# A change to a kernel

A Trainium2 kernel in raw Bass. Each change is traced through the code before it is run; then its result is given, and at the end why.

## The inputs

From the reference program:

~~~python
D_MODEL = 1024
BATCH = 1
SEQ = 256
DEPTH = 2
CHUNK = 64
SB_BLOCK = 128
EPS = 1e-6
GLA_HEADS = 4
GLA_HEAD_K = 64
GLA_HEAD_V = 128
GLA_DK = GLA_HEADS * GLA_HEAD_K
GLA_DV = GLA_HEADS * GLA_HEAD_V
GLA_GATE_RANK = 16
GLA_GATE_NORMALIZER = 16.0
SB_HEADS = 8
SB_HEAD_DIM = 64
SB_D = SB_HEADS * SB_HEAD_DIM
MIX_WIDTH = GLA_DV + SB_D
IN_WIDTH = 2 * GLA_DK + 2 * GLA_DV + GLA_GATE_RANK + 3 * SB_D
CONV_WIDTH = 31
D_FF = -(-8 * D_MODEL // (3 * 256)) * 256
N_EVEN = (DEPTH + 1) // 2
N_ODD = DEPTH // 2
DEPTH_2 = 1
RET_HEADS = 4
RET_QK_DIM = 256
RET_V_DIM = 256
RET_QK = RET_HEADS * RET_QK_DIM
RET_V = RET_HEADS * RET_V_DIM
POOL_WINDOWS = (2, 4, 8, 16)
POOL_GROUPS = 4
POOL_GROUP_DIM = 256
POOL_WIDTH = POOL_GROUPS * POOL_GROUP_DIM
N_BRANCH = 2
IN_WIDTH_2 = 2 * RET_QK + 2 * RET_V + POOL_WIDTH + N_BRANCH * D_MODEL
D_FF_2 = 2816
ROPE_BASE = 10000.0
NORM_EPS = 1e-6
FFN_RES_WEIGHT = 0.5
_drawn_inputs = setup_inputs
def setup_inputs(seed=0):
    out = dict(first_inputs(seed))
    for name, value in second_inputs(seed + 1).items():
        if name != "x":
            out[name + "_2"] = value
    return out
def setup_inputs(seed=0):
    import zlib
    import numpy as np
    out = dict(_drawn_inputs(seed))
    spreads = {}
    factors = {'hy_sb_q_norm': 4.607,
     'hy_sb_k_norm': 5.044,
     'cv_b_pw1': 5.343,
     'cv_ln_b': 5.667,
     'cv_b_pw2': 3.514,
     'norm_ffn1_2': 8.0,
     'norm_mix_2': 5.706,
     'gate_bias_2': 8.0,
     'pool_scale_2': 25.351,
     'norm_ffn2_2': 29.088,
     'norm_final_2': 8.269}
    for name, (base, spread) in spreads.items():
        noise = np.random.default_rng([zlib.crc32(name.encode()), seed]).standard_normal(out[name].shape)
        drawn = base * np.exp(spread * noise) if base else spread * noise
        out[name] = __import__('jax').numpy.asarray(drawn.astype(out[name].dtype))
    for name, factor in factors.items():
        out[name] = (out[name] * factor).astype(out[name].dtype)
    return out
~~~

## The kernel

This version passes the check below. Parts that the changes do not touch are left out, as marked.

~~~python
from contextlib import ExitStack
import concourse.bass as bass
from concourse import mybir
P = 128
D = 1024
T = 256
FC = 11
FAST = 8
UC = 2048
R = 4
S = 4
F32 = mybir.dt.float32
# ... lines 13 to 16 left out
EPS = 1e-6
# ... lines 18 to 21 left out
PARW = 83
# ... lines 23 to 35 left out
    def up(self, name, *key, by=1):
        n = self.made[name] = self.made.get(name, 0) + by
        if key:
            assert self.counting or self.value[name, key] == n
            self.value[name, key] = n
        return self.sem(name), by
    def at(self, name, *key):
        name, key = self.same.get((name, key), (name, key))
        if self.counting:
            return self.sem(name), self.value.get((name, key), 1)
        return self.sem(name), self.value[name, key]
# ... lines 47 to 52 left out
        self.s, self.of, self.before = signals, {}, {}
# ... lines 54 to 56 left out
    def take(self, b, *key):
        self.of[key], self.before[key] = b, self.uses[b]
        self.uses[b] += 1
        return b
# ... lines 61 to 63 left out
    def room(self, *key):
        return self.s.sem(f"empty{self.of[key]}"), self.before[key]
    def full(self, *key):
        return self.s.up(f"full{self.of[key]}", *key)
    def filled(self, *key):
        return self.s.at(f"full{self.of[key]}", *key)
    def empty(self, *key):
        name = f"empty{self.of[key]}"
        self.s.value[name, key] = self.before[key] + 1
        return self.s.sem(name), 1
# ... lines 74 to 77 left out
        self.engine, self.met = engine, {}
    def wait_ge(self, sem, value):
        if self.met.get(sem.name, 0) < value:
            self.met[sem.name] = value
            self.engine.wait_ge(sem, value)
# ... lines 83 to 87 left out
def build(nc, xin, wst, wg, wg2, cst, par, brow, cosin, rmask, pmat, dft, w_dw, b_dw, out):
    NU = wst.shape[0]
    assert NU == sum(UNITS.values())
    with ExitStack() as ctx:
        def sb(name, shape, dt=F32):
            return ctx.enter_context(nc.sbuf_tensor(name, shape, dt))
        sig = Signals(nc, ctx)
        banks = Banks(sig)
        raw = sb("raw", [P, R, UC])
        whi = sb("whi", [P, S, UC], F32R)
        wlo = sb("wlo", [P, S, UC], F32R)
        xh = sb("xh", [P, 8, T], F32R)
        xl = sb("xl", [P, 8, T], F32R)
        yh = sb("yh", [P, 8, T], F32R)
        yl = sb("yl", [P, 8, T], F32R)
        h = sb("h", [P, 2, D])
        kc = sb("kc", [P, NKW])
        pr = sb("pr", [P, PARW])
        st = sb("st", [P, 96])
        sil = sb("sil", [P, 2, T])
        hid = sb("hid", [P, 2, T])
        AR = sb("AR", [P, 14080])
# ... lines 110 to 112 left out
        ps = [ctx.enter_context(nc.psum_tensor(f"ps{i}", [P, 512], F32)) for i in range(8)]
# ... lines 114 to 117 left out
        rstd, ss = st[:, 0:2], st[:, 2:4]
        junk = AR[:, 13056:14080]
# ... lines 120 to 137 left out
        def tcols(t):
            return slice(P * t, P * t + P)
# ... lines 140 to 142 left out
        U, n = {}, 0
# ... lines 144 to 164 left out
        def hi_piece(e, q, v, n, k):
            q.wait_ge(*sig.at(f"raw{v}_{k}", v, k))
            s, cols = piece(v, n, k)
            e.copy(whi[:, s, cols], raw[:, s, cols]).then_inc(*sig.up("hi_piece", v, k))
        def lo_piece(e, q, v, n, k):
            s, cols = piece(v, n, k)
            q.wait_ge(*sig.at("hi_piece", v, k))
            e.tensor_tensor(wlo[:, s, cols], raw[:, s, cols], whi[:, s, cols].bitcast(F32),
                            ALU.subtract).then_inc(*sig.up("lo_piece", v, k))
            if k == n - 1:
                sig.alias("lo", (v,), "lo_piece", (v, k))
        def lo_quarter(e, q, v, k, ready="hi"):
            q.wait_ge(*sig.at(ready, v))
            if v >= S:
                q.wait_ge(*sig.at("used", v - S))
            cols = slice(UC // 4 * k, UC // 4 * k + UC // 4)
            e.scalar_tensor_tensor(out=wlo[:, v % S, cols], in0=raw[:, v % R, cols], scalar=1.0,
                                   in1=whi[:, v % S, cols].bitcast(F32), op0=ALU.mult,
                                   op1=ALU.subtract).then_inc(*sig.up("lo", v) if k == 3 else sig.up("lo_quarter", v, k))
        def hi_half(e, q, v, k):
            q.wait_ge(*sig.at("raw%d" % (v % R), v))
            if v in fast_units:
                q.wait_ge(*sig.at("mixed", v, 1))
            if v >= S:
                q.wait_ge(*sig.at("used", v - S))
            cols = slice(UC // 2 * k, UC // 2 * k + UC // 2)
            e.copy(whi[:, v % S, cols], raw[:, v % R, cols]).then_inc(*sig.up("hi", v) if k else sig.up("hi_half", v))
        def mm3(e, o, ah, al, bh, bl, start, stop, skip=False):
            e.matmul(o, ah, bh, start=start, stop=False, skip_group_check=skip)
            e.matmul(o, ah, bl, start=False, stop=False, skip_group_check=skip)
            return e.matmul(o, al, bh, start=False, stop=stop, skip_group_check=skip)
        def mm(e, o, a, b, start=True, stop=True, skip=False):
            return e.matmul(o, a, b, start=start, stop=stop, skip_group_check=skip)
        def tr(e, o, i):
            return e.transpose(o, i, ident[0:i.shape[0], 0:i.shape[0]])
        def h_at(stage, t, half):
            if stage is None:
                return sig.at("x0%d" % half if t == 0 else "x1", 0)
            if stage == "bp2":
                return sig.at("h_bias", t, half)
            return banks.emptied("acc", stage, t, half)
        def turn_x(e, q, name, after, t, half, src=None, to="x", ready=None):
            b = banks.take_turn(to, name, t, half)
            q.wait_ge(*banks.room(to, name, t, half))
            q.wait_ge(*(ready or h_at(after, t, half)))
# ... lines 210 to 213 left out
            last.then_inc(*banks.full(to, name, t, half))
        def quarter(e, q, key, u, t, j, b, lh, ll, ready):
            if j == 0:
                banks.take(b, key, t)
                q.wait_ge(*banks.room(key, t))
            q.wait_ge(*ready(t, j))
            for k in range(4):
                q.wait_ge(*(sig.at("lo_piece", u + j, k if u + j == 0 else k // 2) if u + j < 2 else lo_at(u + j)))
                kk = 4 * j + k
                s = (u + j) % S
                last = mm3(e, ps[b][:, :], lh[:, kk, tcols(t)], ll[:, kk, tcols(t)], whi[:, s, 512 * k:512 * k + 512],
                           wlo[:, s, 512 * k:512 * k + 512], kk == 0, kk == 7)
            if j == 1:
                last.then_inc(*banks.full(key, t))
                if t == 1:
                    sig.alias("used", (u + 1,), f"full{b}", (key, t))
            elif t == 1:
                last.then_inc(*sig.up("used", u))
        def x_of(name):
            return lambda t, j: banks.emptied("x", name, t, j)
        def chunk(e, q, key, u, ready, bank=(4, 5), lh=xh, ll=xl):
# ... lines 235 to 252 stand in the diff
                    sig.alias("used", (u,), f"full{acc[1]}", ("acc", stage, t, 1))
            elif t == 1:
                end.then_inc(*sig.up("used", u))
        ACC = ((0, 1), (2, 3))
        def norm_act(e, q, name, after, t, x_free=None):
            for half in range(2):
                norm_half_act(e, q, name, t, half, x_free)
            norm_square(e, q, name, after, t)
        def norm_half_act(e, q, name, t, half, x_free=None):
            q.wait_ge(*banks.filled("x", name, t, half))
            if x_free:
                q.wait_ge(*x_free)
            b = banks.of["x", name, t, half]
            for i in range(4):
                k = 4 * half + i
                last = e.activation(xh[:, k, tcols(t)], ps[b][:, 128 * i:128 * i + 128], ACT.Copy, bias=0.0,
                                    scale=parm(name, k))
            last.then_inc(*sig.up("xh", name, t, half))
        def norm_square(e, q, name, after, t):
            for half in range(2):
                q.wait_ge(*h_at(after, t, half))
            if "sumsq" in sig.made:
                q.wait_ge(*sig.last("sumsq"))
            e.activation(junk, h[:, t, :], ACT.Square, bias=0.0, scale=1.0,
                         accum_out=ss[:, t:t + 1]).then_inc(*sig.up("sumsq", name, t))
        def norm_half_dve(e, q, name, t, half):
            q.wait_ge(*sig.at("xh", name, t, half))
            b = banks.of["x", name, t, half]
            for i in range(4):
                k = 4 * half + i
                last = e.scalar_tensor_tensor(out=xl[:, k, tcols(t)], in0=ps[b][:, 128 * i:128 * i + 128],
                                              scalar=parm(name, k), in1=xh[:, k, tcols(t)].bitcast(F32), op0=ALU.mult,
                                              op1=ALU.subtract)
            last.then_inc(*banks.empty("x", name, t, half))
        def norm_var(e, q, name, t):
            q.wait_ge(*sig.at("sumsq", name, t))
            e.tensor_scalar(rstd[:, t:t + 1], ss[:, t:t + 1], 1.0 / D, EPS, ALU.mult,
                            ALU.add).then_inc(*sig.up("var", name, t))
        def norm_dve(e, q, name, t):
            for half in range(2):
                norm_half_dve(e, q, name, t, half)
            norm_var(e, q, name, t)
        def root(e, q, x, n, out_name, *key):
            e.tensor_tensor(x, x, nhalf[:, 0:n], ALU.pow).then_inc(*sig.up(out_name, *key))
        def norm_pool(e, q, name, t):
            q.wait_ge(*sig.at("var", name, t))
            root(e, q, rstd[:, t:t + 1], 1, "rstd", name, t)
        def residual(e, q, stage, before, t, acc, combined=None):
            q.wait_ge(*banks.filled("acc", stage, t, 1))
            for half in range(2):
                cols = slice(512 * half, 512 * half + 512)
                q.wait_ge(*(sig.at("combined", combined, t, half) if combined else h_at(before, t, half)))
                e.tensor_tensor(h[:, t, cols], ps[acc[half]][:, :], h[:, t, cols], ALU.add).then_inc(*banks.empty("acc", stage, t, half))
        def split_turned_act(e, q, to, name, t, half, dh, gain=None, y_free=None):
# ... lines 307 to 313 left out
            else:
                for i in range(4):
                    a = e.activation(dh[:, 4 * half + i, tcols(t)], ps[b][:, 128 * i:128 * i + 128], ACT.Copy, bias=0.0,
                                     scale=gain)
            a.then_inc(*sig.up("turned_hi", to, name, t, half))
        def split_turned_dve(e, q, to, name, t, half, dh, dl, gain=None):
# ... lines 320 to 331 left out
        FF = {"ffn0": ("ff0", 1.0, "hy", "mix1", "mix0"), "ffn1": ("ff1", 1.0, "cv", "n1", "mix1"),
              "n1": ("ffa", 0.5, "ffn1", "nm", "ffn1"), "n2": ("ffb", 0.5, "ret", None, "ret")}
        mix = ar(6144, 3, 512)
# ... lines 335 to 341 left out
        def ff_down(u0, j):
            return u0 + 4 + 3 * j if j < FC - 3 else u0 + 30 + j - (FC - 3)
# ... lines 344 to 354 left out
        def tensor_fast(e, q, f, u, j, products):
            s = u % S
            b11, t1, b21, b22 = (slice(512 * k, 512 * k + 512) for k in range(4))
# ... lines 358 to 378 left out
        def tensor_ffn(e, q, f):
            units, weight, before, following, _ = FF[f]
# ... lines 381 to 423 left out
        def scalar_gate_ffn(e, q, f, j, t):
# ... lines 425 to 429 left out
            e.activation(sil[:, t, :], ps[banks.of[key, t]][:, 0:256], ACT.Silu, bias=0.0,
                         scale=rstd[:, t:t + 1]).then_inc(*sig.up("sil", f, j, t))
        def scalar_hidden(e, q, f, j):
            q.wait_ge(*banks.filled("hid", f, j))
            q.wait_ge(*sig.at("used", ff_down(U[FF[f][0]], FAST - 2 if j < FAST + 2 else FAST - 1)))
            k0 = 2 * (j % 4)
            e.activation(yh[:, k0:k0 + 2, :], halves(banks.of["hid", f, j]), ACT.Copy, bias=0.0,
                         scale=1.0).then_inc(*sig.up("yh", f, j))
        def scalar_turned(e, q, f, j):
# ... lines 439 to 445 left out
            e.activation(turned, ps[banks.of["hid", f, j]][:, :].rearrange("p (k c) -> p k c", k=4), ACT.Copy, bias=0.0,
                         scale=1.0).then_inc(*banks.empty("hid", f, j))
# ... lines 448 to 461 left out
        def scalar_ffn(e, q, f):
            units, weight, before, following, _ = FF[f]
# ... lines 464 to 489 left out
            q.wait_ge(*sig.at("mixed_lo", ff_down(u0, FAST - 1)))
            e.activation(fastw[0], ps[FAST_BANK[0]][:, :], ACT.Copy, bias=0.0, scale=1.0).then_inc(*banks.empty("fast", f, 0))
# ... lines 492 to 515 left out
        def vector_gate_ffn(e, q, f, j, t):
            key = f"{f}_in{j}"
            weight = FF[f][1]
            scale = rstd[:, t:t + 1]
            q.wait_ge(*sig.at("rstd", f, t))
            if weight != 1.0:
                scale = st[:, 92 + t:93 + t]
                if j == 0:
                    e.tensor_scalar(scale, rstd[:, t:t + 1], weight, None, ALU.mult).then_inc(*sig.up("scale", f, t))
                q.wait_ge(*sig.at("scale", f, t))
# ... lines 526 to 532 left out
        def vector_hidden(e, q, f, j):
            k0 = 2 * (j % 4)
# ... lines 535 to 541 left out
                            ALU.subtract).then_inc(*sig.up("turned_lo", f, j))
        def vector_sums(e, q, f, j):
            q.wait_ge(*sig.at("sums_hi", f, j))
            e.tensor_tensor(yfl[:, j % 2, 4:8, :], sums[:, :, :], yfh[:, j % 2, 4:8, :].bitcast(F32),
                            ALU.subtract).then_inc(*sig.up("sums_lo", f, j))
# ... lines 547 to 553 stand in the diff
                q.wait_ge(*sig.at("mixed_lo", v - 3))
            else:
                q.wait_ge(*sig.at("y_free", FF[f][4]))
# ... lines 557 to 562 stand in the diff
            e.tensor_tensor(t4, t2, b21, ALU.subtract).then_inc(*sig.up("mixed", v, 3))
        def vector_mixed(e, q, f, j):
            v = ff_down(U[FF[f][0]], j)
            q.wait_ge(*sig.at("mixed_hi", v))
            e.tensor_tensor(mixl, mix, mixh.bitcast(F32), ALU.subtract).then_inc(*sig.up("mixed_lo", v))
        def vector_combine(e, q, f, steps):
            before = FF[f][2]
# ... lines 570 to 572 left out
            def part(t, half):
                q.wait_ge(*h_at(before, t, half))
                q.wait_ge(*banks.filled("x", f, t, half))
                q.wait_ge(*sig.at("sumsq", f, t))
                return h[:, t, 512 * half:512 * half + 512]
            for step in steps:
                if step == 0:
                    q.wait_ge(*banks.filled("fast", f, 1))
                    o = part(0, 0)
                    e.tensor_tensor(o, product(1), o, ALU.add).then_inc(*banks.empty("fast", f, 1))
                if step == 1:
# ... lines 584 to 586 left out
                    e.tensor_tensor(o, o, c0, ALU.add).then_inc(*sig.up("combined", f, 0, 0))
                    q.wait_ge(*sig.at("combined", f, 0, 0))
                    q.wait_ge(*banks.filled("fast", f, 5))
                    e.tensor_tensor(c0, product(5), c0, ALU.add).then_inc(*banks.empty("fast", f, 5))
                    q.wait_ge(*banks.emptied("fast", f, 5))
                    q.wait_ge(*banks.filled("fast", f, 6))
                    e.tensor_tensor(c1, product(6), c0, ALU.add).then_inc(*banks.empty("fast", f, 6))
                if step == 2:
                    q.wait_ge(*banks.emptied("fast", f, 6))
                    q.wait_ge(*banks.filled("fast", f, 4))
                    e.tensor_tensor(c0, product(4), c0, ALU.add).then_inc(*sig.up("v"))
                    o = part(1, 0)
                    e.tensor_tensor(o, o, c1, ALU.add).then_inc(*sig.up("v"))
                    o = part(1, 1)
                    e.tensor_tensor(o, o, c1, ALU.add).then_inc(*sig.up("v"))
                    q.wait_ge(*sig.last("v"))
                    o = part(0, 1)
                    e.tensor_tensor(o, o, c0, ALU.add).then_inc(*sig.up("v"))
# ... lines 605 to 609 left out
                    e.tensor_tensor(o, product(4), o, ALU.add).then_inc(*banks.empty("fast", f, 4))
                    sig.alias("combined", (f, 1, 1), f"empty{FAST_BANK[4]}", ("fast", f, 4))
                    q.wait_ge(*sig.last("v"))
                    q.wait_ge(*banks.filled("fast", f, 2))
                    o = part(0, 1)
                    e.tensor_tensor(o, product(2), o, ALU.add).then_inc(*banks.empty("fast", f, 2))
                    sig.alias("combined", (f, 0, 1), f"empty{FAST_BANK[2]}", ("fast", f, 2))
        def vector_ffn(e, q, f):
            units, weight, before, following, _ = FF[f]
# ... lines 619 to 624 stand in the diff
            for k in range(4):
                lo_quarter(e, q, u0 + 4, k, "hi_half" if k < 2 else "hi")
# ... lines 627 to 636 stand in the diff
                lo(e, q, d)
                vector_turned(e, q, f, j - 1)
                lo(e, q, d + 1)
                vector_gate_ffn(e, q, f, j, 0)
                vector_sums(e, q, f, j - 1)
# ... lines 642 to 647 stand in the diff
                lo_quarter(e, q, d + 2, 2)
                lo_quarter(e, q, d + 2, 3)
            vector_hidden(e, q, f, FAST)
            vector_combine(e, q, f, (0,))
# ... lines 652 to 666 left out
            vector_gate_ffn(e, q, f, FC - 1, 1)
            lo(e, q, u0 + 33)
            vector_hidden(e, q, f, FC - 1)
            lo(e, q, u0 + 34)
# ... lines 671 to 677 stand in the diff
            a21, a11, a12, a22 = (turned[:, k, :] for k in range(4))
            s1, s2, s3, s4 = (sums[:, k, :] for k in range(4))
            for j in range(FAST):
                q.wait_ge(*banks.emptied("hid", f, j))
# ... lines 682 to 684 left out
                e.tensor_tensor(s1, a21, a22, ALU.add).then_inc(*sig.up("sum1", f, j))
# ... lines 686 to 715 left out
        def tensor_heads(e, q, name, t):
            b = banks.take_turn("turned", name, t)
            q.wait_ge(*banks.room("turned", name, t))
            q.wait_ge(*sig.at("heads", name, t))
            for i in range(4):
                last = tr(e, ps[b][:, P * i:P * i + P], HEADS[name][1][:, t, P * i:P * i + P])
            last.then_inc(*banks.full("turned", name, t))
        def scalar_heads(e, q, name, t):
            q.wait_ge(*banks.filled(name, t))
            q.wait_ge(*sig.at("rstd", "mix0", t))
            if name == "sk":
                q.wait_ge(*sig.at("heads", "sq", t))
            e.activation(sqn[:, t, :], ps[4 + t][:, :], ACT.Copy, bias=0.0,
                         scale=rstd[:, t:t + 1]).then_inc(*banks.empty(name, t))
        def vector_heads(e, q, name, t):
# ... lines 731 to 735 left out
            e.tensor_reduce(s8, tp.rearrange("p (h d) -> p h d", h=8), AXX, ALU.add).then_inc(*sig.up("v"))
            q.wait_ge(*sig.last("v"))
            e.tensor_scalar(s8, s8, 1.0 / 64, EPS, ALU.mult, ALU.add).then_inc(*sig.up("heads_var", name, t))
# ... lines 739 to 746 left out
        def scalar_heads_turned(e, q, name, t):
# ... lines 748 to 750 left out
            e.activation(HEADS[name][0][:, :, tcols(t)],
                         ps[banks.of["turned", name, t]][:, :].rearrange("p (k c) -> p k c", k=4), ACT.Copy, bias=0.0,
                         scale=gq8 if name == "sq" else parm("gk")).then_inc(*banks.empty("turned", name, t))
        def scalar_plain(e, q, name, t):
            q.wait_ge(*banks.filled(name, t))
            e.activation(PLAIN[name][:, t, :], ps[4 + t][:, :], ACT.Copy, bias=0.0,
                         scale=rstd[:, t:t + 1]).then_inc(*banks.empty(name, t))
# ... lines 758 to 814 left out
        def scalar_decays(e, q):
# ... lines 816 to 819 left out
            e.activation(st[:, 24:32], ps[banks.of["decay",]][:, 0:8], ACT.Exp, bias=0.0,
                         scale=1.0 / 16).then_inc(*banks.empty("decay"))
# ... lines 822 to 891 left out
        def scalar_z_values(e, q, g):
            q.wait_ge(*banks.filled("sb", g))
            e.activation(yh[:, 4 + 2 * g:6 + 2 * g, :], halves(2 + g), ACT.Copy, bias=0.0,
                         scale=1.0).then_inc(*sig.up("sb_hi", g))
# ... lines 896 to 910 left out
        def scalar_turn_q(e, q):
            q.wait_ge(*banks.filled("gqT"))
            e.activation(gqT, ps[banks.of["gqT",]][:, :].rearrange("p (j c) -> p j c", j=2), ACT.Copy, bias=0.0,
                         scale=0.125).then_inc(*banks.empty("gqT"))
# ... lines 915 to 920 left out
        def tensor_state(e, q, n):
# ... lines 922 to 930 left out
            last.then_inc(*banks.full("update", n))
# ... lines 932 to 953 left out
        def tensor_queried(e, q, n):
# ... lines 955 to 957 left out
            q.wait_ge(*banks.room("queried", n))
# ... lines 959 to 962 left out
            last.then_inc(*banks.full("queried", n))
        def scalar_queried(e, q, n):
# ... lines 965 to 967 left out
            e.activation(mixn[rows, t, 0:512], ps[banks.of["queried", n]][rows, :], ACT.Copy, bias=0.0,
                         scale=1.0).then_inc(*banks.empty("queried", n))
        def vector_gla_norm(e, q, t):
# ... lines 971 to 979 left out
            e.tensor_reduce(s4, tp.rearrange("p (h d) -> p h d", h=4), AXX, ALU.add).then_inc(*sig.up("v"))
            q.wait_ge(*sig.last("v"))
            e.tensor_scalar(s4, s4, 1.0 / 128, EPS, ALU.mult, ALU.add).then_inc(*sig.up("gla_var", t))
            q.wait_ge(*sig.at("gla_rstd", t))
            e.tensor_tensor(m3, m3, s4.unsqueeze(2).to_broadcast([P, 4, 128]), ALU.mult).then_inc(*sig.up("gla_normed", t))
        def gpsimd_gla_norm(e, q, t):
            q.wait_ge(*sig.at("gla_var", t))
            root(e, q, st[:, 32 + 4 * t:36 + 4 * t], 4, "gla_rstd", t)
        def tensor_hybrid(e, q):
# ... lines 989 to 997 stand in the diff
            quarter(e, q, "sq", u, 1, 0, 5, xh, xl, x)
            quarter(e, q, "sq", u, 1, 1, 5, xh, xl, x)
            q.wait_ge(*sig.at("ld_const", 0))
            u = U["sk"]
            quarter(e, q, "sk", u, 0, 0, 4, xh, xl, x)
            quarter(e, q, "sk", u, 0, 1, 4, xh, xl, x)
            quarter(e, q, "sk", u, 1, 0, 5, xh, xl, x)
            tensor_heads(e, q, "sq", 0)
            quarter(e, q, "sk", u, 1, 1, 5, xh, xl, x)
            u = U["sv"]
            quarter(e, q, "sv", u, 0, 0, 4, xh, xl, x)
            tensor_heads(e, q, "sq", 1)
            quarter(e, q, "sv", u, 0, 1, 4, xh, xl, x)
            tensor_heads(e, q, "sk", 0)
            quarter(e, q, "sv", u, 1, 0, 5, xh, xl, x)
            tensor_heads(e, q, "sk", 1)
# ... lines 1014 to 1075 left out
            q.wait_ge(*banks.emptied("y", "mix", 0, 0))
            out_part(e, q, "hy", u + 2, 0, 0, yh, yl, HACC[0])
            out_part(e, q, "hy", u + 3, 0, 2, yh, yl, HACC[0], last=True)
            q.wait_ge(*banks.emptied("y", "mix", 1, 0))
            out_part(e, q, "hy", u + 2, 1, 0, yh, yl, HACC[1])
            turn_x(e, q, "ffn0", "hy", 0, 0)
            turn_x(e, q, "ffn0", "hy", 0, 1)
            out_part(e, q, "hy", u + 3, 1, 2, yh, yl, HACC[1], last=True)
            sig.alias("y_free", ("mix0",), "full0", ("acc", "hy", 1, 1))
# ... lines 1085 to 1098 stand in the diff
            hi(e, q, 4)
            scalar_heads(e, q, "sq", 1)
            q.wait_ge(*sig.at("ld_wg", 0))
            e.copy(wgh[:, 0:128], wgr).then_inc(*sig.up("wg_hi", 0))
            e.copy(wgh[:, 128:256], wgr)
# ... lines 1104 to 1106 left out
            scalar_heads(e, q, "sk", 0)
# ... lines 1108 to 1156 left out
            for t in range(2):
                q.wait_ge(*banks.emptied("gr", t))
                e.activation(srn[:, t, :], srn[:, t, :], ACT.Silu, bias=0.0, scale=1.0).then_inc(*sig.up("gr_silu", t))
            hi(e, q, 15)
            hi(e, q, 16)
            split_turned_act(e, q, "y", "mix", 0, 0, yh, parm("gla"))
            split_turned_act(e, q, "y", "mix", 1, 0, yh, parm("gla"))
            hi(e, q, 17)
            norm_act(e, q, "ffn0", "hy", 0, sig.at("x_free", "mix0"))
# ... lines 1166 to 1180 stand in the diff
            lo(e, q, 4)
            vector_heads(e, q, "sq", 1)
            q.wait_ge(*sig.at("wg_hi", 0))
            e.tensor_tensor(wgl[:, 0:128], wgr, wgh[:, 0:128].bitcast(F32), ALU.subtract).then_inc(*sig.up("wg_lo", 0))
            q.wait_ge(*sig.at("ld_const", 0))
            lo(e, q, 5)
# ... lines 1187 to 1192 stand in the diff
            vector_z_scores(e, q, 1)
            lo(e, q, 9)
            vector_z_between(e, q, 0)
            vector_z_weights(e, q, 0)
# ... lines 1197 to 1332 left out
        def scalar_glu(e, q, j, t):
            q.wait_ge(*banks.emptied("pw1", j, t))
            e.activation(glu[:, t, 256:512], glu[:, t, 256:512], ACT.Sigmoid, bias=0.0,
                         scale=1.0).then_inc(*sig.up("glu_sig", j, t))
# ... lines 1337 to 1426 left out
        def vector_stats(e, q, t, part):
            c = max(0, part - 1)
            b, c0 = conv_bank(t, c), 256 if part == 1 else 0
            q.wait_ge(*banks.filled("conv", t, c))
            e.bn_stats(bn[:, t, 6 * part:6 * part + 6], ps[b][:, c0:c0 + 256]).then_inc(*sig.up("bn", t, part))
        def vector_moments(e, q, t):
            for part in range(4):
                q.wait_ge(*sig.at("bn", t, part))
            e.bn_aggr(mv[:, 2 * t:2 * t + 2], bn[:, t, :]).then_inc(*sig.up("v"))
            q.wait_ge(*sig.last("v"))
            e.tensor_scalar(mv[:, 2 * t + 1:2 * t + 2], mv[:, 2 * t + 1:2 * t + 2], EPS, None,
                            ALU.add).then_inc(*sig.up("ln_var", t))
        def vector_normed(e, q, t):
            q.wait_ge(*sig.at("ln_rstd", t))
            q.wait_ge(*sig.at("freq_lo", 2, 1))
            for c in range(3):
                at, n = CH[c]
                e.tensor_scalar(xn[:, t, at:at + n], ps[conv_bank(t, c)][:, 0:n], mv[:, 2 * t:2 * t + 1],
                                mv[:, 2 * t + 1:2 * t + 2], ALU.subtract, ALU.mult).then_inc(*banks.empty("conv", t, c))
        def tensor_normed(e, q, t, half):
# ... lines 1447 to 1454 left out
            last.then_inc(*banks.full("normed", t, half))
        def scalar_silu(e, q, t):
            for half in range(2):
# ... lines 1458 to 1460 left out
                for i in range(4):
                    c = 4 * half + i
                    d = e.activation(act[:, c, tcols(t)], ps[b][:, P * i:P * i + P], ACT.Silu, scale=parm("ln_g", c),
                                     bias=parm("ln_b", c))
# ... lines 1465 to 1470 left out
                    if i % 2:
# ... lines 1472 to 1474 left out
                        e.copy(yh[w], act[w]).then_inc(*sig.up("act_hi", t, c))
        def vector_remainder(e, q, t, c):
            w = (slice(None), slice(c - 1, c + 1), tcols(t))
            q.wait_ge(*sig.at("act_hi", t, c))
            e.tensor_tensor(yl[w], act[w], yh[w].bitcast(F32), ALU.subtract).then_inc(*sig.up("act_lo", t, c))
        def tensor_conv(e, q):
            x = x_of("mix1")
            for j in range(4):
                u = U["pw1"] + 2 * j
                for t in range(2):
                    banks.take(4 + t, "pw1", j, t)
                    for i in range(2):
                        if i == 0:
                            q.wait_ge(*banks.room("pw1", j, t))
# ... lines 1489 to 1491 left out
                        for k in range(4):
                            kk = 4 * i + k
                            last = mm3(e, ps[4 + t][:, :], xh[:, kk, tcols(t)], xl[:, kk, tcols(t)],
                                       whi[:, s, 512 * k:512 * k + 512], wlo[:, s, 512 * k:512 * k + 512], kk == 0, kk == 7)
                        if i == 1:
                            last.then_inc(*banks.full("pw1", j, t))
# ... lines 1498 to 1507 left out
            tensor_inverse(e, q, 0)
            tensor_forward(e, q, 2)
            tensor_inverse(e, q, 1)
            tensor_inverse(e, q, 2)
# ... lines 1512 to 1519 stand in the diff
            out_part(e, q, "cv", u + 1, 0, 2, yh, yl, ACC[0])
            q.wait_ge(*sig.at("act_lo", 1, 1))
            out_part(e, q, "cv", u, 1, 0, yh, yl, ACC[1], first=True)
            q.wait_ge(*sig.at("act_lo", 1, 3))
            out_part(e, q, "cv", u + 1, 1, 2, yh, yl, ACC[1])
            q.wait_ge(*sig.at("act_lo", 0, 5))
            out_part(e, q, "cv", u + 2, 0, 4, yh, yl, ACC[0])
            q.wait_ge(*sig.at("act_lo", 0, 7))
            out_part(e, q, "cv", u + 3, 0, 6, yh, yl, ACC[0], last=True)
            q.wait_ge(*sig.at("act_lo", 1, 5))
# ... lines 1530 to 1532 left out
            q.wait_ge(*sig.at("act_lo", 1, 7))
# ... lines 1534 to 1560 left out
        def vector_conv(e, q):
# ... lines 1562 to 1594 left out
            for t in range(2):
                vector_stats(e, q, t, 0)
                vector_stats(e, q, t, 1)
            vector_products(e, q, 2)
            vector_freq(e, q, 2)
            for t in range(2):
# ... lines 1601 to 1615 stand in the diff
            vector_remainder(e, q, 1, 5)
            vector_remainder(e, q, 1, 7)
            lo(e, q, u + 11)
            u = U["pw2"]
            lo(e, q, u + 4)
            lo(e, q, u + 5)
            residual(e, q, "cv", "bp2", 0, ACC[0])
            norm_dve(e, q, "ffn1", 0)
            residual(e, q, "cv", "bp2", 1, ACC[1])
            lo(e, q, u + 6)
        def gpsimd_conv(e, q):
            norm_pool(e, q, "mix1", 1)
            q.wait_ge(*sig.at("ld_bp2", 0))
            for t in range(2):
                for half in range(2):
                    cols = slice(512 * half, 512 * half + 512)
                    q.wait_ge(*h_at("ffn0", t, half))
                    q.wait_ge(*banks.emptied("x", "mix1", t, half))
                    q.wait_ge(*sig.at("sumsq", "mix1", t))
                    e.tensor_tensor(h[:, t, cols], h[:, t, cols], bp2[:, cols], ALU.add).then_inc(*sig.up("h_bias", t, half))
# ... lines 1636 to 1657 left out
        def tensor_pooled(e, q, g):
            b = banks.take_turn("pooled", g)
            q.wait_ge(*banks.room("pooled", g))
# ... lines 1661 to 1663 left out
            for c in (2 * g, 2 * g + 1):
                o = 256 * (c % 2)
                cols = slice(P * c, P * c + P)
                mm(e, ps[b][:, o:o + 256], vn[:, 0, cols], pm[:, g, 0:256], start=c % 2 == 0, stop=False, skip=True)
                last = mm(e, ps[b][:, o + 128:o + 256], vn[:, 1, cols], pm[:, g, 256:384], start=False, stop=True, skip=True)
            last.then_inc(*banks.full("pooled", g))
        def scalar_pooled(e, q, g):
            q.wait_ge(*banks.filled("pooled", g))
            q.wait_ge(*sig.at("y_free", "n1"))
            e.activation(yh[:, 2 * g:2 * g + 2, :], halves(banks.of["pooled", g]), ACT.Copy, bias=0.0,
                         scale=1.0).then_inc(*sig.up("pooled_hi", g))
# ... lines 1675 to 1678 left out
        def scalar_copied(e, q, key, j, t):
# ... lines 1680 to 1683 left out
            e.activation(vn[:, t, 512 * j:512 * j + 512], ps[banks.of[key, t]][:, :], ACT.Copy, bias=0.0,
                         scale=rstd[:, t:t + 1]).then_inc(*banks.empty(key, t))
# ... lines 1686 to 1713 left out
        def scalar_pool_out(e, q):
            for g in range(4):
                q.wait_ge(*banks.filled("pw", g))
                for k in (2 * g, 2 * g + 1):
                    a = e.activation(yh[:, k, :], ps[g][:, 256 * (k % 2):256 * (k % 2) + 256], ACT.Copy, bias=0.0,
                                     scale=parm("pool", k))
# ... lines 1720 to 1882 left out
            tensor_rotary_turn(e, q, "k0", 0)
            quarter(e, q, "q1", RU["q1"], 0, 0, 4, xh, xl, x)
            quarter(e, q, "q1", RU["q1"], 0, 1, 4, xh, xl, x)
            tensor_rotary_turn(e, q, "k0", 1)
# ... lines 1887 to 2019 left out
        def vector_ret(e, q):
# ... lines 2021 to 2095 left out
            residual(e, q, "ret", "n1", 0, RACC[0])
            norm_dve(e, q, "n2", 0)
            residual(e, q, "ret", "n1", 1, RACC[1])
            lo(e, q, RU["out"] + 6)
        def gpsimd_ret(e, q):
            norm_pool(e, q, "nm", 1)
# ... lines 2102 to 2130 stand in the diff
            load(raw[:, 2, :], wst[2], "raw2", 2)
            load(raw[:, 3, :], wst[3], "raw3", 3)
            load(wg2s, wg2, "ld_wg2")
            load(bg, brow["b_gate"], "ld_bg")
            for v in range(R, NU):
                if v == U["ff0"] + 9:
                    q.wait_ge(*sig.at("y_free", "mix0"))
                    load(wk_raw[0:96, :], w_dw, "ld_w_dw")
                    load(ar(11008, 1728), dft, "ld_dft")
                if v == U["ff0"] + 12:
                    load(spec[64:65, 2, :], b_dw, "ld_b_dw")
                if v == U["ff0"] + 31:
                    q.wait_ge(*sig.at("used", ff_down(U["ff0"], FAST - 1)))
                    load(bp1, brow["b_pw1"], "ld_bp1")
                if v == U["pw1"] + 2:
                    for t in range(2):
                        for half in range(2):
                            q.wait_ge(*sig.at("combined", "ffn0", t, half))
                    load(bp2, brow["b_pw2"], "ld_bp2")
                if v == R0 + 4:
                    q.wait_ge(*sig.at("used", ff_down(U["ffa"], FAST - 1)))
                    load(gb, brow["gate_bias"], "ld_gb")
                    load(cosn.rearrange("p a b c -> p (a b c)"), cosin, "ld_cs")
                    load(rm.rearrange("p a b -> p (a b)"), rmask, "ld_rm")
                    load(pm.rearrange("p a b -> p (a b)"), pmat, "ld_pm")
                q.wait_ge(*lo_at(v - R))
# ... lines 2157 to 2166 stand in the diff
            tensor_conv(e, q)
            tensor_ffn(e, q, "ffn1")
            tensor_ffn(e, q, "n1")
            tensor_ret(e, q)
            tensor_ffn(e, q, "n2")
# ... lines 2172 to 2229 left out
    half = 128
# ... lines 2231 to 2318 left out
    par = np.concatenate([
        cols(i["mix_norm"][0]), cols(i["ffn_norm"][0]), cols(i["mix_norm"][1]), cols(i["ffn_norm"][1]),
        cols(i["norm_ffn1_2"][0]), cols(i["norm_mix_2"][0]), cols(i["norm_ffn2_2"][0]), cols(i["hy_gla_norm"][0]),
        twice(i["hy_sb_q_norm"][0]), twice(i["hy_sb_k_norm"][0]), cols(i["cv_ln_g"][0]),
        cols(i["cv_ln_b"][0]), cols(i["pool_scale_2"][0])], axis=1)
# ... lines 2324 to 2353 left out
~~~

## The check

Each version is built for the chip and then run in the instruction-level simulator with its race detector on. The run must end, and the outputs must be finite and agree with the reference within bounds. A version can fail by a data race, a semaphore race, a deadlock, NaN or inf, wrong values, a read of memory that it has not written, or a refusal by the build. The simulator fills memory that was never written with NaN and refuses most reads of bytes that still belong to an earlier tile.

## Change 1, to the kernel above

~~~diff
--- before.py
+++ after.py
@@ -235,18 +235,28 @@
             for t in range(2):
                 for j in range(2):
                     quarter(e, q, key, u, t, j, bank[t], lh, ll, ready)
-        def out_part(e, q, stage, u, t, k0, lh, ll, acc, first=False, last=False):
+        def out_part(e, q, stage, u, t, k0, lh, ll, acc, first=False, last=False, high=None, low=None):
             q.wait_ge(*lo_at(u))
             if first:
                 for half in range(2):
                     banks.take(acc[half], "acc", stage, t, half)
                     q.wait_ge(*banks.room("acc", stage, t, half))
-            for k in range(2):
-                kk = k0 + k
-                for half in range(2):
-                    c = 1024 * k + 512 * half
-                    end = mm3(e, ps[acc[half]][:, :], lh[:, kk, tcols(t)], ll[:, kk, tcols(t)],
-                              whi[:, u % S, c:c + 512], wlo[:, u % S, c:c + 512], first and k == 0, last and k == 1)
+            parts = [(k, half, slice(1024 * k + 512 * half, 1024 * k + 512 * half + 512)) for k in range(2)
+                     for half in range(2)]
+            if low:
+                q.wait_ge(*high)
+                for k, half, c in parts:
+                    mm(e, ps[acc[half]][:, :], lh[:, k0 + k, tcols(t)], whi[:, u % S, c], first and k == 0, False)
+                    mm(e, ps[acc[half]][:, :], lh[:, k0 + k, tcols(t)], wlo[:, u % S, c], False, False)
+                q.wait_ge(*low)
+                for k, half, c in parts:
+                    end = mm(e, ps[acc[half]][:, :], ll[:, k0 + k, tcols(t)], whi[:, u % S, c], False, False)
+            else:
+                for k, half, c in (sorted(parts, key=lambda x: x[1]) if last and stage == "n2" and t == 1 else parts):
+                    end = mm3(e, ps[acc[half]][:, :], lh[:, k0 + k, tcols(t)], ll[:, k0 + k, tcols(t)],
+                              whi[:, u % S, c], wlo[:, u % S, c], first and k == 0, last and k == 1)
+                    if (last and stage == "n2") and t == 1 and k == 1 and half == 0:
+                        end.then_inc(*banks.full("acc", stage, t, 0))
             if last:
                 end.then_inc(*banks.full("acc", stage, t, 1))
                 if t == 1:
@@ -547,7 +557,7 @@
         def vector_mix(e, q, f, j):
             v = ff_down(U[FF[f][0]], j)
             b11, b12, b21, b22 = (raw[:, v % R, 512 * k:512 * k + 512] for k in range(4))
-            t2, t3, t4 = (mix[:, k, :] for k in range(3))
+            t3 = mix[:, 1, :]
             q.wait_ge(*sig.at("raw%d" % (v % R), v))
             if j:
                 q.wait_ge(*sig.at("mixed_hi", v - 3))
@@ -557,6 +567,10 @@
             e.tensor_tensor(t3, b22, b12, ALU.subtract).then_inc(*sig.up("mixed", v, 0))
             q.wait_ge(*sig.at("mixed", v, 0))
             e.tensor_tensor(b12, b12, b11, ALU.subtract).then_inc(*sig.up("mixed", v, 1))
+        def vector_mix_rest(e, q, f, j):
+            v = ff_down(U[FF[f][0]], j)
+            b12, b21, b22 = (raw[:, v % R, 512 * k:512 * k + 512] for k in range(1, 4))
+            t2, t4 = mix[:, 0, :], mix[:, 2, :]
             q.wait_ge(*sig.at("mixed", v, 1))
             e.tensor_tensor(t2, b22, b12, ALU.subtract).then_inc(*sig.up("mixed", v, 2))
             q.wait_ge(*sig.at("mixed", v, 2))
@@ -619,6 +633,7 @@
             u0 = U[units]
             norm_dve(e, q, f, 1)
             vector_mix(e, q, f, 0)
+            vector_mix_rest(e, q, f, 0)
             lo(e, q, u0 + 3)
             vector_gate_ffn(e, q, f, 0, 0)
             vector_gate_ffn(e, q, f, 0, 1)
@@ -627,10 +642,11 @@
             vector_turned(e, q, f, 0)
             vector_gate_ffn(e, q, f, 1, 0)
             vector_mixed(e, q, f, 0)
+            vector_sums(e, q, f, 0)
             lo(e, q, u0 + 5)
             vector_mix(e, q, f, 1)
-            vector_sums(e, q, f, 0)
             vector_gate_ffn(e, q, f, 1, 1)
+            vector_mix_rest(e, q, f, 1)
             lo(e, q, u0 + 6)
             for j in range(2, FAST + 1):
                 d = ff_down(u0, j - 1)
@@ -642,6 +658,7 @@
                 vector_mixed(e, q, f, j - 1)
                 if j < FAST:
                     vector_mix(e, q, f, j)
+                    vector_mix_rest(e, q, f, j)
                 lo_quarter(e, q, d + 2, 0)
                 vector_gate_ffn(e, q, f, j, 1)
                 lo_quarter(e, q, d + 2, 1)
@@ -671,7 +688,7 @@
             residual(e, q, f, before, 0, ACC[0], combined=f)
             if following:
                 norm_dve(e, q, following, 0)
-            residual(e, q, f, before, 1, ACC[1], combined=f)
+                residual(e, q, f, before, 1, ACC[1], combined=f)
             lo(e, q, u0 + 35)
         def gpsimd_ffn(e, q, f):
             norm_pool(e, q, f, 1)
@@ -989,9 +1006,19 @@
             x = x_of("mix0")
             q.wait_ge(*sig.at("ld_ident", 0))
             turn_x(e, q, "mix0", None, 0, 0)
+            u = U["sq"]
+            banks.take(4, "sq", 0)
+            q.wait_ge(*banks.room("sq", 0))
+            q.wait_ge(*sig.at("xh", "mix0", 0, 0))
+            for k in range(4):
+                q.wait_ge(*sig.at("hi_piece", 0, k))
+                mm(e, ps[4][:, :], xh[:, k, 0:P], whi[:, 0, 512 * k:512 * k + 512], k == 0, False)
             turn_x(e, q, "mix0", None, 0, 1)
-            u = U["sq"]
-            quarter(e, q, "sq", u, 0, 0, 4, xh, xl, x)
+            q.wait_ge(*x(0, 0))
+            for k in range(4):
+                q.wait_ge(*sig.at("lo_piece", 0, k))
+                mm(e, ps[4][:, :], xh[:, k, 0:P], wlo[:, 0, 512 * k:512 * k + 512], False, False)
+                mm(e, ps[4][:, :], xl[:, k, 0:P], whi[:, 0, 512 * k:512 * k + 512], False, False)
             turn_x(e, q, "mix0", None, 1, 0)
             turn_x(e, q, "mix0", None, 1, 1)
             quarter(e, q, "sq", u, 0, 1, 4, xh, xl, x)
@@ -1085,14 +1112,16 @@
         def scalar_hybrid(e, q):
             e.preload_act_table_set("natural_log_exp_and_others")
             q.wait_ge(*sig.at("ld_par", 0))
-            for half in range(2):
-                norm_half_act(e, q, "mix0", 0, half)
-                hi_piece(e, q, 0, 4, 2 * half)
-                hi_piece(e, q, 0, 4, 2 * half + 1)
-            norm_square(e, q, "mix0", None, 0)
+            norm_half_act(e, q, "mix0", 0, 0)
+            for k in range(4):
+                hi_piece(e, q, 0, 4, k)
+            norm_half_act(e, q, "mix0", 0, 1)
             hi_piece(e, q, 1, 2, 0)
             hi_piece(e, q, 1, 2, 1)
-            norm_act(e, q, "mix0", None, 1)
+            norm_half_act(e, q, "mix0", 1, 0)
+            norm_half_act(e, q, "mix0", 1, 1)
+            norm_square(e, q, "mix0", None, 0)
+            norm_square(e, q, "mix0", None, 1)
             hi(e, q, 2)
             hi(e, q, 3)
             scalar_heads(e, q, "sq", 0)
@@ -1166,15 +1195,17 @@
             hi(e, q, 18)
         def vector_hybrid(e, q):
             q.wait_ge(*sig.at("ld_par", 0))
-            for half in range(2):
-                norm_half_dve(e, q, "mix0", 0, half)
-                lo_piece(e, q, 0, 4, 2 * half)
-                lo_piece(e, q, 0, 4, 2 * half + 1)
-            norm_var(e, q, "mix0", 0)
+            norm_half_dve(e, q, "mix0", 0, 0)
+            for k in range(4):
+                lo_piece(e, q, 0, 4, k)
+            norm_half_dve(e, q, "mix0", 0, 1)
             lo_piece(e, q, 1, 2, 0)
             lo_piece(e, q, 1, 2, 1)
+            norm_half_dve(e, q, "mix0", 1, 0)
+            norm_half_dve(e, q, "mix0", 1, 1)
             e.tensor_scalar(gq8, parm("gq"), 0.125, None, ALU.mult).then_inc(*sig.up("gq8", 0))
-            norm_dve(e, q, "mix0", 1)
+            norm_var(e, q, "mix0", 0)
+            norm_var(e, q, "mix0", 1)
             lo(e, q, 2)
             lo(e, q, 3)
             vector_heads(e, q, "sq", 0)
@@ -1187,6 +1218,7 @@
             vector_heads(e, q, "sk", 0)
             lo(e, q, 6)
             vector_heads(e, q, "sk", 1)
+            q.wait_ge(*sig.at("heads", "sk", 1))
             lo(e, q, 7)
             vector_z_scores(e, q, 0)
             lo(e, q, 8)
@@ -1512,8 +1544,7 @@
             tensor_normed(e, q, 0, 0)
             tensor_normed(e, q, 0, 1)
             u = U["pw2"]
-            q.wait_ge(*sig.at("act_lo", 0, 1))
-            out_part(e, q, "cv", u, 0, 0, yh, yl, ACC[0], first=True)
+            out_part(e, q, "cv", u, 0, 0, yh, yl, ACC[0], first=True, high=sig.at("act_hi", 0, 1), low=sig.at("act_lo", 0, 1))
             tensor_normed(e, q, 1, 0)
             tensor_normed(e, q, 1, 1)
             q.wait_ge(*sig.at("act_lo", 0, 3))
@@ -1601,15 +1632,14 @@
                 vector_stats(e, q, t, 2)
             vector_stats(e, q, 0, 3)
             vector_moments(e, q, 0)
+            vector_stats(e, q, 1, 3)
+            vector_normed(e, q, 0)
+            vector_moments(e, q, 1)
             lo_quarter(e, q, u + 9, 0)
-            vector_normed(e, q, 0)
-            vector_stats(e, q, 1, 3)
-            vector_moments(e, q, 1)
-            lo_quarter(e, q, u + 9, 1)
             vector_remainder(e, q, 0, 1)
             vector_normed(e, q, 1)
-            lo_quarter(e, q, u + 9, 2)
-            lo_quarter(e, q, u + 9, 3)
+            for k in range(1, 4):
+                lo_quarter(e, q, u + 9, k)
             for t, c in ((0, 3), (0, 5), (0, 7), (1, 1), (1, 3)):
                 vector_remainder(e, q, t, c)
             lo(e, q, u + 10)
@@ -2102,29 +2132,53 @@
             gpsimd_ret_norm(e, q, 0)
             gpsimd_ret_norm(e, q, 1)
             norm_pool(e, q, "n2", 0)
+        ms = st[:, 84:86]
         fin = ar(0, 1024)
         res = ar(1024, 2, D)
         def scalar_out(e, q):
-            for t in range(2):
-                norm_square(e, q, "out", "n2", t)
+            norm_square(e, q, "out", "n2", 0)
+            for half in range(2):
+                q.wait_ge(*h_at("n2", 1, half))
+                q.wait_ge(*(sig.at("sumsq", "out", 0) if half == 0 else sig.at("mean_half", 0)))
+                e.activation(junk[:, 512 * half:512 * half + 512], h[:, 1, 512 * half:512 * half + 512], ACT.Square, bias=0.0,
+                             scale=1.0 / 32, accum_out=ms[:, half:half + 1]).then_inc(*sig.up("mean_half", half))
+            q.wait_ge(*sig.at("rstd", "out", 1))
+            q.wait_ge(*sig.at("gained", 1, 1))
+            e.activation(res[:, 1, 512:1024], res[:, 1, 512:1024], ACT.Copy, bias=0.0,
+                         scale=rstd[:, 1:2]).then_inc(*sig.up("out_right", 1))
         def vector_out(e, q):
-            for t in range(2):
-                norm_var(e, q, "out", t)
-                q.wait_ge(*sig.at("rstd", "out", t))
-                q.wait_ge(*sig.at("ld_fin", 0))
-                e.scalar_tensor_tensor(out=res[:, t, :], in0=h[:, t, :], scalar=rstd[:, t:t + 1], in1=fin, op0=ALU.mult,
-                                       op1=ALU.mult).then_inc(*sig.up("out", t))
+            norm_var(e, q, "out", 0)
+            q.wait_ge(*sig.at("rstd", "out", 0))
+            q.wait_ge(*sig.at("ld_fin", 0))
+            e.scalar_tensor_tensor(out=res[:, 0, :], in0=h[:, 0, :], scalar=rstd[:, 0:1], in1=fin, op0=ALU.mult,
+                                   op1=ALU.mult).then_inc(*sig.up("out", 0))
+            for half in range(2):
+                cols = slice(512 * half, 512 * half + 512)
+                q.wait_ge(*banks.filled("acc", "n2", 1, half))
+                q.wait_ge(*sig.at("combined", "n2", 1, half))
+                e.tensor_tensor(h[:, 1, cols], ps[ACC[1][half]][:, :], h[:, 1, cols],
+                                ALU.add).then_inc(*banks.empty("acc", "n2", 1, half))
+                q.wait_ge(*h_at("n2", 1, half))
+                e.tensor_tensor(res[:, 1, cols], h[:, 1, cols], fin[:, cols], ALU.mult).then_inc(*sig.up("gained", 1, half))
+            for half in range(2):
+                q.wait_ge(*sig.at("mean_half", half))
+            q.wait_ge(*sig.at("rstd", "n2", 1))
+            e.tensor_scalar(rstd[:, 1:2], ms[:, 0:1], ms[:, 1:2], EPS, ALU.add, ALU.add).then_inc(*sig.up("var", "out", 1))
+            q.wait_ge(*sig.at("rstd", "out", 1))
+            q.wait_ge(*sig.at("gained", 1, 0))
+            e.tensor_scalar(res[:, 1, 0:512], res[:, 1, 0:512], rstd[:, 1:2], None, ALU.mult).then_inc(*sig.up("out_left", 1))
         def sync_program(e, q):
             def load(dst, src, name, key=0):
                 e.dma_start(dst, src).then_inc(*sig.up(name, key, by=16))
             load(h[:, 0, 0:512], xin[0][:, 0:512], "x00")
+            load(pr[:, :], par, "ld_par")
             load(ident, cst[:, 0:P], "ld_ident")
-            load(h[:, 0, 512:1024], xin[0][:, 512:1024], "x01")
-            load(pr[:, :], par, "ld_par")
             for v, n in ((0, 4), (1, 2)):
                 for k in range(n):
                     s, cols = piece(v, n, k)
                     e.dma_start(raw[:, v, cols], wst[v][:, cols]).then_inc(*sig.up(f"raw{v}_{k}", v, k, by=16))
+                if v == 0:
+                    load(h[:, 0, 512:1024], xin[0][:, 512:1024], "x01")
             load(h[:, 1, :], xin[1], "x1")
             load(wgr, wg, "ld_wg")
             load(kc[:, P:NKW], cst[:, P:NKW], "ld_const")
@@ -2157,10 +2211,13 @@
                 load(raw[:, v % R, :], wst[v], "raw%d" % (v % R), v)
             q.wait_ge(*sig.at("used", ff_down(U["ffb"], FAST - 1)))
             load(fin, brow["norm_final"], "ld_fin")
-            for t in range(2):
-                q.wait_ge(*sig.at("out", t))
-                e.dma_start(out[t], res[:, t, :]).then_inc(*sig.up("stored", t, by=16))
-            q.wait_ge(*sig.at("stored", 1))
+            q.wait_ge(*sig.at("out", 0))
+            e.dma_start(out[0], res[:, 0, :]).then_inc(*sig.up("stored", 0, by=16))
+            for half in range(2):
+                cols = slice(512 * half, 512 * half + 512)
+                q.wait_ge(*sig.at(("out_left", "out_right")[half], 1))
+                e.dma_start(out[1][:, cols], res[:, 1, cols]).then_inc(*sig.up("stored", 1, half, by=16))
+            q.wait_ge(*sig.at("stored", 1, 1))
         def tensor_program(e, q):
             tensor_hybrid(e, q)
             tensor_ffn(e, q, "ffn0")
~~~

### Trace

1. Hunks in order.
- `out_part`: new `high`/`low` arguments, a split product order, and for `n2`, t=1 a half-major order with an extra `full2` increment.
- `vector_mix`: split into itself (t3, b12) and `vector_mix_rest` (t2, t4), over `raw`, `mix` and semaphore `mixed`.
- `vector_ffn`: `vector_sums(0)` moves before `lo(u0+5)`, `vector_gate_ffn(1,1)` goes between the two parts of mix 1, and the t=1 residual is kept only if `following`.
- `tensor_hybrid`: the first quarter of `sq` is spelled out around `turn_x(0,1)`, bank 4.
- `scalar_hybrid`, `vector_hybrid`: piece, norm and square order; one added wait on `heads sk 1`.
- `tensor_conv`, `vector_conv`: first `pw2` part uses high/low; stats, normed and quarters are reordered.
- Output: `ms = st[:, 84:86]`, `mean_half`, `gained`, `out_left`, `out_right`; `res[:,1]` in halves.
- Sync: load order at the start, three stores at the end.

2. Opening of `tensor_hybrid`. Products for k=0..3: hi·hi with `start` at k=0 only, then hi·lo and lo·hi with start False. That is 12 matmuls, the same set as `mm3` over kk=0..3. `quarter(..., 0, 1, ...)` adds kk=4..7 with stop at 7 and raises `full4`. The old j=0, t=0 quarter raised nothing, so no increment is lost. `take(4,"sq",0)` happens once, since `quarter` takes only at j==0. Operands: `xh mix0 0 0` covers k=0..3, `hi_piece 0,k` covers `whi`, `lo_piece 0,k` covers `wlo`, and `x(0,0)` is the release by `norm_half_dve`, raised by the last `xl` write. All reads have writers.

3. Does `turn_x(0,1)` clear the open group in bank 4? The Trainium skill (PSUM page) says `first_mm` clears a bank's bits, only of the written bank. The transposes go to the bank that `take_turn("x", ...)` picks; the list is left out. The kernel runs `turn_x` 1,0 and 1,1 between the two quarters of bank 4 before the change too, which needs those picks to avoid bank 4. The pick for 0,1 is not printed, so a small doubt remains.

4. Deadlock at the start? Scalar: xh(0,0), hi 0..3, xh(0,1), hi of unit 1, xh(1,0), xh(1,1), squares. Tensor: turn 0,0; needs xh(0,0) and hi 0..3; turn 0,1; needs xl(0,0) and lo 0..3; turns 1,0 and 1,1. Vector: xl(0,0), lo 0..3, xl(0,1), lo of unit 1, xl(1,0), xl(1,1), var. Every wait between these lists points to an earlier item of another list: xh(0,1) needs turn 0,1, which needs hi 0..3 and the load of `x01`. Turn 1,1 may need the release of x(0,1), which vector gives before xl(1,0). `norm_var(0)` needs `sumsq`, which scalar gives after xh(1,1), and xl(1,1) does not need var. `scalar_heads` needs `rstd`, after both squares. No cycle.

5. Counts of the pieces: `hi_piece` 1..4 then 5,6; `lo_piece` the same, one engine each. `quarter` waits `lo_piece(1, k//2)`, 5 or 6. They agree. The load of `x01` and `ld_par` have their own semaphores, so queue order is not relied upon; `norm_square(0)` waits both `x00` and `x01`.

6. `q.wait_ge(*sig.at("heads","sk",1))` before `lo(7)`. `vector_heads("sk",1)` precedes it on the same queue. The raising line is left out; `tensor_heads` waits the same name, so it exists. It can only hang if the value depends on vector's later work, and nothing printed does that.

7. Mix split. j=0: mix then rest, as before. j=1: mix raises mixed(v,0),(v,1), then gate(1,1), then rest raises (v,2),(v,3). No other mix lies between, so the four counts stay consecutive. t2 and t4 keep the protection by `mixed_lo`/`mixed_hi` waited in `vector_mix`. `raw` slot v%4 is reloaded only after `lo_at(v)`, and `lo(d)` with d=u0+7 comes in the j=2 trip, after the rest. b12 is read after `mixed(v,1)`, so the same-engine read is guarded.

8. Can gate(1,1) or the earlier sums(0) deadlock? gate(1,1) needs scalar's Silu for j=1, t=1. If scalar waited `mixed(v,3)` of unit u0+7 first, a cycle would result; the order in `scalar_ffn` is left out. `hi_half` of a fast unit waits only `mixed(v,1)`, already raised before the gate, and the `mix` copy is consumed by `vector_mixed(1)` in the j=2 trip, later than gate(1,1). For sums(0), scalar's `sums_hi` would have to follow something needing `mixed(u0+7,1)` or `lo(u0+5)`; the j≥2 trips already put sums(j-1) before mix(j). Nothing printed closes a cycle, and the rest is unseen.

9. `pw2` first part: `yh` for c-1..c comes from `act_hi(0,1)`, `yl` from `act_lo(0,1)`, waited before `ll`. Products: 4×(hi·hi, hi·lo), then 4×lo·hi. start is `first and k == 0`, which hits each of banks 0 and 1 once, at its first matmul; the two lie in different banks. `low` is a nonempty tuple, hence true. Bank room is waited through `room`. t=0 and not last, so no increment is due.

10. `vector_conv`: stats(1,3) before normed(0) needs the conv bank for t=1, c=2, filled by `tensor_inverse(2)`, which precedes `tensor_normed`. moments(1) needs the four bn parts, all before. remainder(0,1) follows normed(0), and tensor reaches `act_lo(0,1)` without needing normed(1). Quarters 0..3 of u+9 remain in order and precede the use of that unit. No cycle.

11. `n2` last part, t=1: sorted gives (0,0),(1,0),(0,1),(1,1). At k=1, half 0, `full2` rises after bank 2's last matmul; matmuls complete in program order. Half 1 raises `full3`. Vector reads bank 2 while TensorE writes bank 3: the PSUM page puts collisions on one bank × quadrant, so none arises. Stop is set at k==1 for both.

12. Residual for t=1 is now in `vector_out`, waiting `filled(...,half)` and `combined n2 1 half`, and raising the same `empty` keys. `h_at("n2",1,half)` in scalar and vector resolves to those. For the other stages `following` is set, so their residual stays.

13. Does `res[:,0]` in AR now get written while TensorE works on t=1? `out 0` follows residual 0, which waits `full` of acc n2 0 1. `fin` was loaded beside it after `used(ff_down(U["ffb"], FAST-1))`, the end of the fast operands in AR; the tail multiplies `yh`/`yl` and `whi`/`wlo`, separate tensors. Closed as far as printed.

14. Mean: scale 1/32 squared gives 1/1024, and the accumulators add to the mean square. `tensor_scalar(rstd, ms0, ms1, EPS, add, add)` is ms0+ms1+EPS, after both `mean_half`; a `[P,1]` scalar operand is legal. ACT is strict FIFO, so earlier reads of `rstd[:,1:2]` by ScalarE precede `mean_half`. Pool then takes the power after `var out 1`. junk: half 0 waits `sumsq out 0`, covering the overwrite for both halves. `st[:,84:86]` may share with old statistics, but scalar writes it after `h_at n2`, long after vector's use of those.

15. Scaling: left half on vector after `gained 1 0` and `rstd`; right half on scalar after `gained 1 1` and `rstd`. The halves are disjoint. `fin` is waited through `ld_fin` before. Stores: 16, 32, 48; the last wait is the total 48, all increments. Each store waits for its producer.

16. Weighing: values, counts and bank use agree. The riskiest new access is vector reading bank 2 during the last matmuls; `end.then_inc(*banks.full("acc", stage, t, 0))` after the bank's final matmul closes it. Remaining doubt is a cycle in the unseen scalar order around gate(1,1) and sums(0), and the x bank turn. The forecast is a pass.

Verdict before the run: it passes the check (chance of passing: 84 in 100).

### Result

The version passed the check. It also gave the right result on a Trainium2 chip.

## Why change 1 passed

A near version failed with a semaphore race:

~~~text
SemaphoreRace: SP (I-485) waits for semaphore $203 out >= 2, which can be met by DVE (I-10755) (incremented it to 1), Activation (I-8400) (incremented it to 2) and also by DVE (I-10755) (incremented it to 1), DVE (I-10771) (incremented it to 3): on hardware the wait may pass after either.
~~~

From that version to this one:

~~~diff
--- before.py
+++ after.py
@@ -2146,5 +2146,5 @@
             q.wait_ge(*sig.at("gained", 1, 1))
             e.activation(res[:, 1, 512:1024], res[:, 1, 512:1024], ACT.Copy, bias=0.0,
-                         scale=rstd[:, 1:2]).then_inc(*sig.up("out", 1, 1))
+                         scale=rstd[:, 1:2]).then_inc(*sig.up("out_right", 1))
         def vector_out(e, q):
             norm_var(e, q, "out", 0)
@@ -2167,5 +2167,5 @@
             q.wait_ge(*sig.at("rstd", "out", 1))
             q.wait_ge(*sig.at("gained", 1, 0))
-            e.tensor_scalar(res[:, 1, 0:512], res[:, 1, 0:512], rstd[:, 1:2], None, ALU.mult).then_inc(*sig.up("out", 1, 0))
+            e.tensor_scalar(res[:, 1, 0:512], res[:, 1, 0:512], rstd[:, 1:2], None, ALU.mult).then_inc(*sig.up("out_left", 1))
         def sync_program(e, q):
             def load(dst, src, name, key=0):
@@ -2216,5 +2216,5 @@
             for half in range(2):
                 cols = slice(512 * half, 512 * half + 512)
-                q.wait_ge(*sig.at("out", 1, half))
+                q.wait_ge(*sig.at(("out_left", "out_right")[half], 1))
                 e.dma_start(out[1][:, cols], res[:, 1, cols]).then_inc(*sig.up("stored", 1, half, by=16))
             q.wait_ge(*sig.at("stored", 1, 1))
~~~

The t=1 result is now finished by two engines and stored in two halves: VectorE scales `res[:, 1, 0:512]` and ScalarE scales `res[:, 1, 512:1024]`. Nothing orders these two against each other after `rstd out 1`, so a shared counter cannot say which one finished. Here each has its own name, `sig.up("out_left", 1)` and `sig.up("out_right", 1)`, and `out` is raised only by VectorE for t=0. Each SP wait, `sig.at(("out_left", "out_right")[half], 1)`, can therefore be met by one increment.

The near version raised `out` from both engines. Its message says the wait `out >= 2` can be met by DVE I-10755 plus Activation I-8400, or by I-10755 plus DVE I-10771. `up` numbers increments in the order the code is traced, not the order they run. Judging by the ids, the ScalarE increment likely took 1, the t=0 one 2 and the left half 3, so the wait named is likely the one for `out[0]`. The message does not say which store follows.

The deciding rule comes from the message: a wait that different increments can meet is a semaphore race, where an increment that it did not count is ordered neither after the wait nor after the increments that it counted. The values hold too: scale `1.0 / 32` squares to 1/1024, and `tensor_scalar` adds both halves and `EPS` once.

The trace in hindsight. The forecast was right. Step 15 comes nearest, with "Each store waits for its producer". It does not say why separate names are needed for two engines, and step 16 ranks bank 2 as the riskiest place instead.

Step 8 is false in "waits only `mixed(v,1)`": `hi_half` also waits `raw` and, for v >= S, `used` of v - S. The counts 12 matmuls, pieces 5 and 6, and stores 16, 32, 48 recount correctly.

Steps 3, 6, 8 and 13 rest on left-out lines, and step 14 guesses about `st[:,84:86]`. The pass settles, for the simulator, the doubts about a cycle around gate(1,1) and sums(0) and about the x bank turn; the run on the chip gave the right result.

To carry over. When a tile's final scaling is split between two engines whose increments nothing orders, and each half is waited for on its own, check that each half's completion has a semaphore that only that engine raises, since values numbered at tracing do not tell which unordered increment arrived.
